# A change to a kernel

A Trainium2 kernel in Tile for eight cores. Each change is traced through the code before it is run; then its result is given, and at the end why.

## The inputs

From the reference program:

~~~python
D_MODEL = 1024
BATCH = 1
SEQ = 1024
DEPTH = 1
DEC_BATCH = 1
DEC_SEQ = 1024
PAST_LEN = 128
N_META = 16
GRID_W = 64
HEAD_DIM = 64
N_Q_HEADS = 8
N_KV_HEADS = 2
ATTN_WIDTH = N_Q_HEADS * HEAD_DIM
KV_WIDTH = N_KV_HEADS * HEAD_DIM
LRU_WIDTH = D_MODEL - ATTN_WIDTH
LRU_BLOCKS = 8
LRU_BLOCK_W = LRU_WIDTH // LRU_BLOCKS
IN_WIDTH = ATTN_WIDTH + 2 * KV_WIDTH + 2 * LRU_WIDTH
CONV_W = 4
CONV_LEFT = 2
LRU_C = 8.0
ROPE_AXIS_DIM = HEAD_DIM // 2
ROPE_THETA = 10000.0
Q_BLOCK = 128
FFN_HIDDEN = -(-8 * D_MODEL // (3 * 256)) * 256
EPS = 1e-6
kernel_name = "hymba_griffin_axial_gqa_encoder"
_drawn_inputs = setup_float32
def setup_float32(seed: int = 0) -> dict:
    key = jax.random.key(0)
    ks = jax.random.split(key, 24)
    f32 = jnp.float32
    nrm = lambda k, shape, scale: scale * jax.random.normal(k, shape, f32)
    gain = lambda k, shape: 1.0 + 0.02 * jax.random.normal(k, shape, f32)
    u = jax.random.uniform(ks[14], (DEPTH, 2, LRU_WIDTH), f32, minval=0.9, maxval=0.999)
    s = u ** (1.0 / LRU_C)
    lru_lam = jnp.log(s) - jnp.log1p(-s)
    return {
        "x_prompt": jax.random.normal(ks[0], (BATCH, SEQ, D_MODEL), f32),
        "x_sample": jax.random.normal(ks[1], (DEC_BATCH, DEC_SEQ, D_MODEL), f32),
        "meta_tokens": nrm(ks[2], (N_META, D_MODEL), 1.0),
        "norm_mix_g": gain(ks[3], (DEPTH, D_MODEL)),
        "w_in": nrm(ks[4], (DEPTH, D_MODEL, IN_WIDTH), D_MODEL ** -0.5),
        "q_norm_g": gain(ks[5], (DEPTH, HEAD_DIM)),
        "k_norm_g": gain(ks[6], (DEPTH, HEAD_DIM)),
        "conv_w": nrm(ks[7], (DEPTH, CONV_W, LRU_WIDTH), CONV_W ** -0.5),
        "conv_b": nrm(ks[8], (DEPTH, LRU_WIDTH), 0.01),
        "lru_w_a": nrm(ks[9], (DEPTH, 2, LRU_BLOCKS, LRU_BLOCK_W, LRU_BLOCK_W), LRU_BLOCK_W ** -0.5),
        "lru_b_a": nrm(ks[10], (DEPTH, 2, LRU_WIDTH), 0.01),
        "lru_w_x": nrm(ks[11], (DEPTH, 2, LRU_BLOCKS, LRU_BLOCK_W, LRU_BLOCK_W), LRU_BLOCK_W ** -0.5),
        "lru_b_x": nrm(ks[12], (DEPTH, 2, LRU_WIDTH), 0.01),
        "lru_lam": lru_lam,
        "attn_out_g": gain(ks[15], (DEPTH, ATTN_WIDTH)),
        "lru_out_g": gain(ks[16], (DEPTH, LRU_WIDTH)),
        "w_out": nrm(ks[17], (DEPTH, D_MODEL, D_MODEL), D_MODEL ** -0.5),
        "norm_ffn_g": gain(ks[18], (DEPTH, D_MODEL)),
        "w_gate_up": nrm(ks[19], (DEPTH, D_MODEL, 2 * FFN_HIDDEN), D_MODEL ** -0.5),
        "w_down": nrm(ks[20], (DEPTH, FFN_HIDDEN, D_MODEL), FFN_HIDDEN ** -0.5),
        "final_norm_g": gain(ks[21], (D_MODEL,)),
    }
def setup_float32(seed=0):
    import zlib
    import numpy as np
    out = dict(_drawn_inputs(seed))
    spreads = {}
    factors = {'q_norm_g': 4.66,
     'k_norm_g': 4.675,
     'lru_b_a': 21.95,
     'lru_b_x': 8.0,
     'attn_out_g': 14.993,
     'lru_out_g': 15.025,
     'norm_ffn_g': 5.18,
     'final_norm_g': 7.489}
    for name, (base, spread) in spreads.items():
        noise = np.random.default_rng([zlib.crc32(name.encode()), seed]).standard_normal(out[name].shape)
        drawn = base * np.exp(spread * noise) if base else spread * noise
        out[name] = __import__('jax').numpy.asarray(drawn.astype(out[name].dtype))
    for name, factor in factors.items():
        out[name] = (out[name] * factor).astype(out[name].dtype)
    return out
def setup_inputs():
    return {k: jnp.asarray(v).astype(jnp.bfloat16) for k, v in setup_float32(0).items()}
~~~

## The kernel

This version passes the check below. Parts that the changes do not touch are left out, as marked.

~~~python
import numpy as np
import concourse.bass as bass
from concourse import mybir
from concourse.libnrt import ArmIdentity
from concourse.replica_groups import get_dma_mask_from_physical
F32 = mybir.dt.float32
BF = mybir.dt.bfloat16
ACT = mybir.ActivationFunctionType
ALU = mybir.AluOpType
AX = mybir.AxisListType
EPS = 1e-6
D = 1024
# ... lines 13 to 17 left out
DEPTH = 3
# ... lines 19 to 21 left out
def _core_table():
# ... lines 23 to 26 left out
    ra = row[:, None] * freqs
# ... lines 28 to 37 left out
def kernel(tc, ins, outs):
    nc = tc.nc
    V, S, G, T, SY = nc.vector, nc.scalar, nc.gpsimd, nc.tensor, nc.sync
# ... lines 41 to 51 left out
    with es:
        cst = es.enter_context(tc.sbuf_pool(name="cst", bufs=1))
        wp = es.enter_context(tc.sbuf_pool(name="wp", bufs=1))
        keep = es.enter_context(tc.sbuf_pool(name="keep", bufs=1))
        pp = es.enter_context(tc.psum_pool(name="pp", bufs=1))
        def ps(tag, shape, dt=F32, name="ps"):
            return pp.tile(shape, dt, name=name, tag=tag, bufs={"A": 2, "B": 2, "M": 1, "O": 1, "F": 2}[tag])
        x_sb = keep.tile([128, 3, D], BF, name="x_sb")
        tab = cst.tile([128, TW], F32, name="tab")
        idf = cst.tile([128, 128], F32, name="idf")
        idb = cst.tile([128, 128], BF, name="idb")
# ... lines 63 to 67 left out
        S.dma_start(out=idf[:], in_=ident_d[:, :])
        S.dma_start(out=prow0[:], in_=ins["norm_mix_g"][0, :].rearrange("(k p) -> k p", p=128))
# ... lines 70 to 80 left out
        wring = []
        def dep(i, j):
            tc.add_manual_dep(i.ins, j.ins.name, mybir.DependencyInfo(mybir.DependencyClass.Sync, mybir.DependencyReason.DATA), reason="order")
        def wload(name, src, pool=None):
            t = wp.tile([128, 8, 256], BF, name=name, tag="w", bufs=NW) if pool is None else pool.tile([128, 8, 256], BF, name=name, tag="w2", bufs=NW2)
            i = SY.dma_start(out=t[:] if src.shape[1] == 8 else t[:].rearrange("p (k h) n -> p k (h n)", k=2), in_=src)
            wring.append(i)
            if len(wring) > DEPTH:
                dep(i, wring[-1 - DEPTH])
            return t
# ... lines 91 to 94 left out
        SY.dma_start(out=x_sb[0:16, 2, :], in_=ins["meta_tokens"][:, :])
        SY.dma_start(out=x_sb[16:17, 2, :], in_=xs[0][0, 0:1, :])
        SY.dma_start(out=x_sb[17:18, 2, :], in_=xs[1][0, 0:1, :])
        SY.dma_start(out=tab[:], in_=table[bass.ds(base, 128), :])
        SY.dma_start(out=gk[:], in_=ins["k_norm_g"][0, :].partition_broadcast(128))
        load_win(3)
        load_win(4)
        SY.dma_start(out=gq[:], in_=ins["q_norm_g"][0, :].partition_broadcast(128))
# ... lines 103 to 118 left out
        gusrc = ins["w_gate_up"][0].rearrange("(k p) (two n) -> p k two n", p=128, two=2)
# ... lines 120 to 123 left out
        wk = es.enter_context(tc.sbuf_pool(name="wk", bufs=1))
        was = contextlib.ExitStack()
        wa = was.enter_context(tc.sbuf_pool(name="wa", bufs=1))
        onesf = cst.tile([128, 128], F32, name="onesf")
# ... lines 128 to 131 left out
        warm = cst.tile([128, 1], F32, name="warm")
# ... lines 133 to 135 left out
        gffn, gao, glo = prm2[:, 0:8], prm2[:, 8:12], prm2[:, 12:16]
# ... lines 137 to 149 left out
        qT = [keep.tile([128, 8, 128], BF, name="qT%d" % s) for s in range(2)]
# ... lines 151 to 157 left out
        gl = wk.tile([128, 4, 256], BF, name="gl")
        glg = wk.tile([128, 4, 256], BF, name="glg")
# ... lines 160 to 163 left out
        ra = cst.tile([128, 2], F32, name="ra")
        rl = cst.tile([128, 2], F32, name="rl")
# ... lines 166 to 186 left out
        S.activation(out=warm[:], in_=onesf[:, 0:1], func=ACT.Exp)
        def pe_warm(n, tag="O", src=None):
            pw = ps(tag, [128, 512], name="pw")
            for _ in range(n):
                r = glg[:, 0:2, :] if src is None else src
                T.matmul(pw[:], lhsT=r.rearrange("p a b -> p (a b)")[:, 0:128] if src is None else idb[:], rhs=r, start=True, stop=True, skip_group_check=True)
        pe_warm(5)
        V.tensor_copy(out=idb[:], in_=idf[:])
        def xtr(s):
            n = 128 if s < 2 else NE
            pt = ps("A", [128, 8, 128], BF, name="xtp")
# ... lines 198 to 207 left out
        p0 = ps("M", [128, 8], BF, name="p0")
        T.transpose(p0[:, 0:8], prow0[:], idb[0:8, 0:8])
        V.tensor_copy(out=gmix[:], in_=p0[:, 0:8])
        def pkm(s):
            n = 128 if s < 2 else NE
            pk = ps("B" if s < 2 else "F", [128, 256], name="pk")
# ... lines 214 to 227 left out
        p1 = ps("M", [128, 44], BF, name="p1")
        T.transpose(p1[:], prow1[:], idb[0:44, 0:44])
# ... lines 230 to 233 left out
        V.tensor_copy(out=prm[:], in_=p1[:])
        V.scalar_tensor_tensor(out=e1[:], in0=lam, scalar=-1.0, in1=lam, op0=ALU.mult, op1=ALU.max)
        S.activation(out=e1[:], in_=e1[:], func=ACT.Exp, scale=-1.0)
        S.activation(out=e1[:], in_=e1[:], func=ACT.Ln, bias=onesf[:, 0:1])
        pe_warm(3)
# ... lines 239 to 250 left out
        for a in range(8):
            S.activation(out=dcv[:, a, :], in_=idb[:], func=ACT.Copy, scale=prm[:, a:a + 1])
        kev(0, pk0)
        kev(1, pk1)
        def plm(c):
            pl = ps("A", [128, TT], name="pl")
            for k in range(8):
                T.matmul(pl[:], lhsT=win[3 + c // 2][:, k, (c % 2) * 128:(c % 2) * 128 + 128], rhs=xT[:, k, :], start=(k == 0), stop=(k == 7))
# ... lines 259 to 271 left out
        def kchain(lo, hi):
            c0, c1, g = lo * 64, hi * 64, hi - lo
            V.tensor_tensor(out=ksq[:, c0:c1], in0=kf[:, c0:c1], in1=kf[:, c0:c1], op=ALU.mult)
            V.tensor_reduce(out=kss[:, lo:hi], in_=ksq[:, c0:c1].rearrange("p (a d) -> p a d", d=64), axis=AX.X, op=ALU.add)
# ... lines 276 to 278 left out
            if lo == 0:
# ... lines 280 to 282 left out
                V.tensor_tensor(out=kt1[:, c0:c1], in0=kt1[:, c0:c1], in1=kt2[:, c0:c1], op=ALU.add)
# ... lines 284 to 286 left out
            yield
# ... lines 288 to 292 left out
        pkt = ps("O", [128, 4, 128], BF, name="pkt")
        for a in range(4):
            T.transpose(pkt[:, a, :], krot[:, a, :], idb[:])
        kdone = V.tensor_copy(out=kv_mine[:, 0:512], in_=pkt[:].rearrange("p a t -> p (a t)"))
        dep(wring[-2], kdone)
        with tc.collective(replica_groups=GROUPS, shared_outs=[kv_all[:]], sems=1) as cc:
            i0 = cc.remote_dma_broadcast_einops(kv_all[:], kv_mine[:], remote_sem=cc.sems[0], repeat="R p f -> S p R f")
            cc.wait_inc(cc.sems[0], i0, acquire=[kv_all[:]])
        rtab(gq, CQ[:], SQ[:])
        prb = ps("M", [128, TT], name="prb")
        T.matmul(prb[:], lhsT=onesf[:], rhs=diag[:], start=True, stop=True)
        S.copy(out=Rb[:], in_=prb[:])
        for a in range(8, 16):
            S.activation(out=dcv[:, a, :], in_=idb[:], func=ACT.Copy, scale=prm[:, a:a + 1])
        S.activation(out=warm[:], in_=onesf[:, 0:1], func=ACT.Exp)
# ... lines 308 to 316 left out
        V.tensor_scalar(out=emt[:], in0=ext[:, :, 14:16], scalar1=is0, scalar2=None, op0=ALU.mult)
        V.tensor_scalar(out=epv[:, :, 0:4], in0=ext[:, :, 18:22], scalar1=not0, scalar2=None, op0=ALU.mult)
        def slab_rest(s, E):
            E.tensor_copy(out=slab[s][:, :, 2:18], in_=ext[:, :, 0:16])
            E.tensor_copy(out=slab[s][:, :, 18:19], in_=ext[:, :, 16 + s:17 + s])
            E.tensor_tensor(out=slab[s][:, :, 19:21], in0=epv[:, :, 2 * s:2 * s + 2], in1=emt[:], op=ALU.add)
            E.tensor_scalar(out=slab[s][:, :, 149:150], in0=ext[:, :, 22 + s:23 + s], scalar1=not7, scalar2=None, op0=ALU.mult)
        slab_rest(0, V)
        slab_rest(1, G)
        kmc = kchain(4, 6)
        next(kmc)
        wo = [load_k2("wo%d" % c, ins["w_out"][0, c * 256:(c + 1) * 256, :]) for c in range(4)]
        gu = [load_gu(j) for j in range(6)]
        def kmeta():
            pkm2 = ps("M", [128, 2, 16], BF, name="pkm")
            for a in range(2):
                T.transpose(pkm2[:, a, :], krot[0:16, 4 + a, :], idb[0:16, 0:16])
            V.tensor_copy(out=kT_m[:], in_=pkm2[:])
        QS = [{}, {}]
        def q_proj(s):
            pq = ps("O" if s == 0 else "F", [128, 512], name="pq")
            for k in range(8):
                for c in range(2):
                    T.matmul(pq[:, c * 256:(c + 1) * 256], lhsT=xT[:, k, s * 128:(s + 1) * 128], rhs=win[c][:, k, :], start=(k == 0 and c == 0), stop=(k == 7), skip_group_check=True)
            t1 = wa.tile([128, 8, 64], F32, name="qt1_%d" % s, tag="qs", bufs=4)
            t2 = wa.tile([128, 8, 64], F32, name="qt2_%d" % s, tag="qs", bufs=4)
            qn = wa.tile([128, 8, 64], F32, name="qn%d" % s, tag="qs", bufs=4)
            qrot = wa.tile([128, 8, 128], BF, name="qrot%d" % s, tag="qrot")
            qss = wa.tile([128, 8], F32, name="qss%d" % s)
            G.memset(qrot[:, :, 64:65], 0.0)
            p8 = pq[:].rearrange("p (h d) -> p h d", h=8)
            S.activation(out=t1[:], in_=p8, func=ACT.Square, scale=rx[:, s:s + 1])
            QS[s] = (t1, t2, qn, qrot, qss, p8)
        def q_stat(s):
            t1, t2, qn, qrot, qss, p8 = QS[s]
            V.tensor_reduce(out=qss[:], in_=t1[:], axis=AX.X, op=ALU.add)
            rsqrt(qss[:], qss[:], 1.0 / 64, 8)
            G.tensor_scalar(out=qss[:], in0=qss[:], scalar1=rx[:, s:s + 1], scalar2=None, op0=ALU.mult)
        def q_norm(s):
            t1, t2, qn, qrot, qss, p8 = QS[s]
            V.tensor_tensor(out=qn[:], in0=p8, in1=qss[:].unsqueeze(2).to_broadcast([128, 8, 64]), op=ALU.mult)
        def q_rope(s, E, E2):
            t1, t2, qn, qrot, qss, p8 = QS[s]
            q4 = qn[:].rearrange("p h (a e i) -> p h a e i", a=2, e=2)
            t4 = t2[:].rearrange("p h (a e i) -> p h a e i", a=2, e=2)
            s4 = SQ[:].rearrange("p (a e i) -> p a e i", a=2, e=2)
            E2.tensor_tensor(out=t1[:], in0=qn[:], in1=CQ[:].unsqueeze(1).to_broadcast([128, 8, 64]), op=ALU.mult)
            for hh in range(2):
                E.tensor_tensor(out=t4[:, :, :, hh, :], in0=q4[:, :, :, 1 - hh, :], in1=s4[:, :, hh, :].unsqueeze(1).to_broadcast([128, 8, 2, 16]), op=ALU.mult)
            E.tensor_tensor(out=t1[:], in0=t1[:], in1=t2[:], op=ALU.add)
            E.tensor_copy(out=qrot[:, :, 0:64], in_=t1[:])
            E2.tensor_tensor(out=qrot[:, :, 65:128], in0=t1[:, :, 0:63], in1=qrot[:, :, 0:63], op=ALU.subtract)
        def q_tr(s, tag="M"):
            qrot = QS[s][3]
            pqt = ps(tag, [128, 8, 128], BF, name="pqt")
            for hd in range(8):
                T.transpose(pqt[:, hd, :], qrot[:, hd, :], idb[:])
            if s:
                return lambda: V.tensor_copy(out=qT[s][:], in_=pqt[:])
            V.tensor_copy(out=qT[s][:], in_=pqt[:])
# ... lines 377 to 379 left out
        def lru_alloc(s):
            w = wa if s == 0 else wk
            L[s].update(
                cc=w.tile([128, 4, 147], BF, name="cc%d" % s),
                tr=(wk.tile([128, 4, 147], F32, name="tr_f", tag="hf", bufs=2), wk.tile([128, 4, 128], F32, name="tr_b", tag="hb", bufs=2)),
# ... lines 385 to 390 left out
                recv=keep.tile([128, 8, 16], F32, name="recv%d" % s))
            G.memset(L[s]["ta"][:], 0.0)
            G.memset(L[s]["tu"][:], 0.0)
        def conv(s, cp):
            pc = ps("F", [128, 2, 147], name="pc")
            for ci in range(2):
                c = cp * 2 + ci
                for j in range(4):
                    T.matmul(pc[:, ci, :], lhsT=dcv[:, j * 4 + c, :], rhs=slab[s][:, c, j:j + 147], start=(j == 0), stop=(j == 3), skip_group_check=True)
            for ci in range(2):
                c = cp * 2 + ci
                if s:
                    S.activation(out=L[s]["cc"][:, c, :], in_=pc[:, ci, :], func=ACT.Identity, bias=prm[:, 16 + c:17 + c])
                    continue
                V.tensor_scalar(out=L[s]["cc"][:, c, :], in0=pc[:, ci, :], scalar1=prm[:, 16 + c:17 + c], scalar2=None, op0=ALU.add)
        def gates(s, c, d, tag="F"):
            X = L[s]
            n, o = ((147, 0), (128, 19))[d]
            pgt = ps(tag, [128, 2, 147], name="pgt")
            for gi in range(2):
                T.matmul(pgt[:, gi, 0:n], lhsT=wbd[:, gi, d * 4 + c, :], rhs=X["cc"][:, c, o:147], start=True, stop=True, skip_group_check=True)
            for gi in range(2):
                bias = hba[:, gi * 8 + d * 4 + c:gi * 8 + d * 4 + c + 1]
                dst = (X["tr"], X["ti"])[gi][d][:, c, :]
                kw = dict(accum_out=X["sumt"][:, 4 * d + c:4 * d + c + 1]) if gi == 0 else {}
                S.activation(out=dst, in_=pgt[:, gi, 0:n], func=ACT.Tanh, bias=bias, scale=0.5, **kw)
        def lru_a(s, d):
            X = L[s]
            n = (147, 128)[d]
            for c in range(4):
                S.activation(out=X["a"][d][:, c, 0:n], in_=X["tr"][d][:, c, :], func=ACT.Exp, bias=sh[:, 4 * d + c:4 * d + c + 1], scale=sh[:, 4 * d + c:4 * d + c + 1])
        def lru_ac(s, d, c):
            X = L[s]
            n = (147, 128)[d]
            S.activation(out=X["a"][d][:, c, 0:n], in_=X["tr"][d][:, c, :], func=ACT.Exp, bias=sh[:, 4 * d + c:4 * d + c + 1], scale=sh[:, 4 * d + c:4 * d + c + 1])
        def lru_sum(s):
            X = L[s]
            V.tensor_reduce(out=X["msum"][:], in_=X["tr"][0][:, :, 0:19], axis=AX.X, op=ALU.add)
            V.tensor_tensor(out=X["sumt"][:, 0:4], in0=X["sumt"][:, 0:4], in1=X["msum"][:], op=ALU.subtract)
            V.tensor_tensor(out=X["sumt"][:], in0=X["sumt"][:], in1=sh[:], op=ALU.mult)
            V.tensor_tensor(out=X["sumt"][:], in0=X["sumt"][:], in1=s64[:], op=ALU.add)
            S.activation(out=X["pay"][:, 0:8], in_=X["sumt"][:], func=ACT.Exp)
        def lru_ti(s, d):
            X = L[s]
            n = (147, 128)[d]
            V.tensor_scalar(out=X["ti"][d][:], in0=X["ti"][d][:], scalar1=1.0, scalar2=None, op0=ALU.add)
            V.tensor_tensor(out=X["ti"][d][:], in0=X["ti"][d][:], in1=X["cc"][:, :, 147 - n:147], op=ALU.mult)
        def lru_om_a(s, d):
            X = L[s]
            n = (147, 128)[d]
            a = X["a"][d]
            om = wk.tile([128, 4, 147], F32, name="om", tag="om", bufs=2)
            V.scalar_tensor_tensor(out=om[:, :, 0:n], in0=a[:, :, 0:n], scalar=-1.0, in1=a[:, :, 0:n], op0=ALU.mult, op1=ALU.mult)
            V.tensor_scalar(out=om[:, :, 0:n], in0=om[:, :, 0:n], scalar1=1.0, scalar2=0.0, op0=ALU.add, op1=ALU.max)
            return om
        def lru_om_b(s, d, om):
            n = (147, 128)[d]
            mu = wk.tile([128, 4, 147], BF, name="mu", tag="mu", bufs=2)
            S.activation(out=mu[:, :, 0:n], in_=om[:, :, 0:n], func=ACT.Sqrt)
            L[s]["mu%d" % d] = mu
        def lru_scan(s, d):
            X = L[s]
            n = (147, 128)[d]
            a, u = X["a"][d], X["u"][d]
            if d == 0:
                G.memset(a[:, :, 0:1], 0.0)
                G.memset(a[:, :, 18:19], 0.0)
            else:
                G.memset(a[:, :, 128:129], 0.0)
            V.tensor_tensor(out=u[:, :, 0:n], in0=X["mu%d" % d][:, :, 0:n], in1=X["ti"][d][:], op=ALU.mult)
            if d == 0:
                V.memset(u[:, :, 18:19], 0.0)
                h_f = wk.tile([128, 4, 147], F32, name="h_f", tag="hf", bufs=2)
                V.tensor_tensor_scan(flat(h_f), flat(a), flat(u), 0.0, ALU.mult, ALU.add)
                V.tensor_copy(out=X["pay"][:, 8:12], in_=h_f[:, :, 146])
                V.tensor_copy(out=X["tu"][:, 0, :, 0], in_=h_f[:, :, 15])
            else:
                G.memset(u[:, :, 128:129], 0.0)
                h_b = wk.tile([128, 4, 129], F32, name="h_b", tag="hb", bufs=2)
                V.tensor_tensor_scan(flat(h_b)[:, ::-1], flat(a)[:, ::-1], flat(u)[:, ::-1], 0.0, ALU.mult, ALU.add)
                V.tensor_copy(out=X["pay"][:, 12:16], in_=h_b[:, :, 0])
        def lru_send(s):
            X = L[s]
            with tc.collective(replica_groups=GROUPS, shared_outs=[X["recv"][:]], sems=1) as cc:
                i0 = cc.remote_dma_broadcast_einops(X["recv"][:], X["pay"][:], remote_sem=cc.sems[0], repeat="R p f -> S p R f")
                cc.wait_inc(cc.sems[0], i0, acquire=[X["recv"][:]])
        def lru_fold(s):
            X = L[s]
            ta, tu = X["ta"], X["tu"]
            tf = wk.tile([128, 2, 4, 9], F32, name="tf%d" % s)
            rv = X["recv"][:].rearrange("p r (w d c) -> p r w d c", w=2, d=2)
            for d in range(2):
                for w, dst in ((0, ta), (1, tu)):
                    src = rv[:, :, w, d, :] if d == 0 else rv[:, ::-1, w, d, :]
                    V.tensor_copy(out=dst[:, d, :, 1:9], in_=src.rearrange("p r c -> p c r"))
            V.tensor_tensor_scan(tf[:].rearrange("p d c j -> p (d c j)"), ta[:].rearrange("p d c j -> p (d c j)"), tu[:].rearrange("p d c j -> p (d c j)"), 0.0, ALU.mult, ALU.add)
            sel = wk.tile([128, 2, 4, 8], F32, name="sel%d" % s)
            V.tensor_tensor(out=sel[:], in0=tf[:, :, :, 0:8], in1=tab[:, 132:148].rearrange("p (d j) -> p d j", d=2).unsqueeze(2).to_broadcast([128, 2, 4, 8]), op=ALU.mult)
            cy = wk.tile([128, 2, 4], F32, name="cy%d" % s)
            V.tensor_reduce(out=cy[:], in_=sel[:], axis=AX.X, op=ALU.add)
            V.tensor_copy(out=X["u"][0][:, :, 18], in_=cy[:, 0, :])
            V.tensor_copy(out=X["u"][1][:, :, 128], in_=cy[:, 1, :])
        def lru_scan2(s, d):
            X = L[s]
            a, u = X["a"][d], X["u"][d]
            g = wk.tile([128, 4, (147, 129)[d]], BF, name="g_%d%d" % (d, s), tag="g_%d" % d)
            sl = slice(None) if d == 0 else slice(None, None, -1)
            V.tensor_tensor_scan(flat(g)[:, sl], flat(a)[:, sl], flat(u)[:, sl], 0.0, ALU.mult, ALU.add)
            X["g%d" % d] = g
        def lru_y(s):
            X = L[s]
            g_f, g_b = X["g0"], X["g1"]
            y = wk.tile([128, 4, 128], BF, name="y%d" % s, tag="y")
            ts = slice(s * 128, s * 128 + 128)
            V.tensor_tensor(out=g_b[:, :, 0:128], in0=g_f[:, :, 19:147], in1=g_b[:, :, 0:128], op=ALU.add)
            V.tensor_tensor(out=y[:], in0=g_b[:, :, 0:128], in1=gl[:, :, ts], op=ALU.mult)
            V.tensor_tensor(out=yg[:, s], in0=g_b[:, :, 0:128], in1=glg[:, :, ts], op=ALU.mult)
            V.tensor_tensor(out=y[:], in0=y[:], in1=y[:], op=ALU.mult)
            X["y"] = y
        def lru_rl(s):
            pss = ps("M", [128, 1], name="pss")
            for c in range(4):
                T.matmul(pss[:], lhsT=L[s]["y"][:, c, :], rhs=onesb[:], start=(c == 0), stop=(c == 3))
            V.tensor_scalar(out=rl[:, s:s + 1], in0=pss[:], scalar1=0.25 / 512, scalar2=EPS, op0=ALU.mult, op1=ALU.add)
            G.tensor_tensor(out=rl[:, s:s + 1], in0=rl[:, s:s + 1], in1=mhalf[:, 0:1], op=ALU.pow)
            G.tensor_scalar(out=rl[:, s:s + 1], in0=rl[:, s:s + 1], scalar1=0.5, scalar2=None, op0=ALU.mult)
        AT = [{}, {}]
        def att_alloc(s):
            AT[s] = dict(mx=wk.tile([128, 8, 2], F32, name="mx%d" % s), mxm=wk.tile([128, 8], F32, name="mxm%d" % s),
                         mz=wk.tile([128, 8, 65], BF, name="mz%d" % s, tag="mz"), onat=wk.tile([128, 512], BF, name="onat", tag="onat"))
            G.memset(AT[s]["mz"][:], 0.0)
        def att_meta(s):
            pm = ps("M", [128, 8, 16], name="pmeta")
            for hd in range(8):
                T.matmul(pm[:, hd, :], lhsT=qT[s][:, hd, :], rhs=kT_m[:, hd // 4, :], start=(hd == 0), stop=True, skip_group_check=True)
            return lambda: V.tensor_reduce(out=AT[s]["mxm"][:], in_=pm[:], axis=AX.X, op=ALU.max, negate=True)
        def att_nat(s, hd, half):
            kc = (s * 2 + hd // 4) * 128
            pn = ps("A", [128, 512], name="pn")
# ... lines 530 to 543 stand in the diff
            n = 128 if t else 16
            pst = ps("B", [128, 512], name="pst")
            lk = kv_all[:, t - 1, kc:kc + 128] if t else kT_m[:, v, :]
            T.matmul(pst[0:n, :], lhsT=lk, rhs=qT[s][:, 4 * v:4 * v + 4, :].rearrange("p h t -> p (h t)"), start=True, stop=True)
            pT = wk.tile([128, 512], BF, name="pT", tag="pT", bufs=4)
            S.activation(out=pT[0:n, :], in_=pst[0:n, :], func=ACT.Exp, scale=0.125)
            return pT
        def att_pv(s, v, t, pT):
            n = 128 if t else 16
            vc = 512 + (s * 2 + v) * 65
            vv = kv_all[:, t - 1, vc:vc + 65] if t else V_m[:, v, :]
            if t == 0:
                AT[s][v] = ps("O", [128, 4, 65], name="po")
            for hd in range(4):
                T.matmul(AT[s][v][:, hd, :], lhsT=pT[0:n, hd * 128:(hd + 1) * 128], rhs=vv, start=(t == 0 and hd == 0), stop=(t == 8), skip_group_check=True)
        def att_o(s, v):
            X = AT[s]
            po = X[v]
            rs = wk.tile([128, 4], F32, name="rs", tag="rs", bufs=2)
            V.reciprocal(out=rs[:], in_=po[:, :, 64])
            V.tensor_tensor(out=X["onat"][:, v * 256:(v + 1) * 256].rearrange("p (h d) -> p h d", h=4), in0=po[:, :, 0:64], in1=rs[:].unsqueeze(2).to_broadcast([128, 4, 64]), op=ALU.mult)
        def att_tr(s, v):
            onat = AT[s]["onat"]
            vs = slice(v * 256, v * 256 + 256)
            S.activation(out=junk[:, vs], in_=onat[:, vs], func=ACT.Square, accum_out=ssa[:, s, v:v + 1])
            pot = ps("M", [128, 2, 128], BF, name="pot")
            for k in range(2):
                T.transpose(pot[:, k, :], onat[:, (2 * v + k) * 128:(2 * v + k + 1) * 128], idb[:])
            V.tensor_tensor(out=oT[:, 2 * v:2 * v + 2, s, :], in0=pot[:], in1=gao[:, 2 * v:2 * v + 2].unsqueeze(2).to_broadcast([128, 2, 128]), op=ALU.mult)
        def att_ra(s):
            V.tensor_tensor(out=ra[:, s:s + 1], in0=ssa[:, s, 0:1], in1=ssa[:, s, 1:2], op=ALU.add)
            rsqrt(ra[:, s:s + 1], ra[:, s:s + 1], 1.0 / 512, 1)
        def wo_mm(s, part, half):
            hs = slice(half * 512, half * 512 + 512)
            po = ps("AB"[part], [128, 512], name="p_o")
# ... lines 579 to 586 stand in the diff
            V.tensor_tensor(out=rf[:, s:s + 1], in0=ssh[:, s, 0:1], in1=ssh[:, s, 1:2], op=ALU.add)
            rsqrt(rf[:, s:s + 1], rf[:, s:s + 1], 1.0 / D, 1)
        def ffn_in_b(s):
            x2 = wk.tile([128, D], BF, name="x2", tag="x2")
            pt = ps("M", [128, 8, 128], BF, name="x2p")
            for hf in range(2):
                V.tensor_scalar(out=x2[:, hf * 512:hf * 512 + 512], in0=h[:, s, hf * 512:hf * 512 + 512], scalar1=rf[:, s:s + 1], scalar2=None, op0=ALU.mult)
                for k in range(4 * hf, 4 * hf + 4):
                    T.transpose(pt[:, k, :], x2[:, k * 128:(k + 1) * 128], idb[:])
            for hf in range(2):
                V.tensor_tensor(out=x2T[:, s, 4 * hf:4 * hf + 4], in0=pt[:, 4 * hf:4 * hf + 4, :], in1=gffn[:, 4 * hf:4 * hf + 4].unsqueeze(2).to_broadcast([128, 4, 128]), op=ALU.mult)
        def nstep(pend, nat, s):
            if pend:
                pend.pop(0)()
            if nat:
                pend.append(att_nat(s, *nat.pop(0)))
        lru_alloc(0)
        lru_alloc(1)
        q_proj(0)
        conv(0, 0)
        q_stat(0)
        conv(0, 1)
        V.tensor_scalar(out=hba[:], in0=prm[:, 20:36], scalar1=0.5, scalar2=None, op0=ALU.mult)
        V.tensor_scalar(out=e2[:], in0=lam, scalar1=-1.0, scalar2=0.0, op0=ALU.mult, op1=ALU.max)
        V.tensor_tensor(out=e1[:], in0=e1[:], in1=e2[:], op=ALU.add)
        V.tensor_scalar(out=sh[:], in0=e1[:], scalar1=-4.0, scalar2=None, op0=ALU.mult)
        V.tensor_scalar(out=s64[:], in0=sh[:], scalar1=128.0, scalar2=None, op0=ALU.mult)
        for _ in kmc:
            pass
        p2 = ps("M", [128, 16], BF, name="p2")
        T.transpose(p2[:], prow2[:], idb[0:16, 0:16])
        V.tensor_copy(out=prm2[:], in_=p2[:])
        def gate_gen():
            for c in range(4):
                pg = ps("B", [128, 256], name="pg")
                for k in range(8):
                    T.matmul(pg[:], lhsT=win[5 + c // 2][:, k, (c % 2) * 128:(c % 2) * 128 + 128], rhs=xT[:, k, 0:256], start=(k == 0), stop=(k == 7))
                gx = wa.tile([128, 256], BF, name="gx%d" % c, tag="gx", bufs=4)
                V.tensor_tensor(out=gx[:], in0=pg[:], in1=Rb[:, 0:256], op=ALU.mult)
                GX.append(gx)
                yield
        GX = []
        gg = gate_gen()
        idx = 0
        for d in range(2):
            for c in range(4):
                gates(0, c, d)
                if idx == 0:
                    q_norm(0)
# ... lines 636 to 642 stand in the diff
        q_tr(0)
        lru_a(0, 0)
        lru_a(0, 1)
# ... lines 646 to 654 stand in the diff
            for t in range(9):
                pts[t] = att_st(s, v, t)
                if t >= 2:
                    att_pv(s, v, t - 2, pts.pop(t - 2))
                hook(t)
# ... lines 660 to 730 stand in the diff
        dn = [load_k2("dn%d" % j, ins["w_down"][0, j * 256:(j + 1) * 256, :]) for j in range(11)]
        actT = [keep.tile([128, 22, 128], BF, name="actT0", tag="actT")]
        def gu_group(s, j, pf, i, two, w):
            for k in range(8):
                T.matmul(pf[:, i, two, :], lhsT=w[two][:, k, i * 128:i * 128 + 128], rhs=x2T[:, s, k, :], start=(k == 0), stop=(k == 7), skip_group_check=True)
        def gu_fin(s, j, pf, pool):
            th = pool.tile([128, 2, 128], F32, name="th", tag="th", bufs=2)
            tg = pool.tile([128, 2, 128], F32, name="tg", tag="tg", bufs=2)
            S.activation(out=th[:], in_=pf[:, :, 0, :], func=ACT.Tanh, scale=0.5)
            def fin():
                V.scalar_tensor_tensor(out=tg[:], in0=th[:], scalar=1.0, in1=pf[:, :, 0, :], op0=ALU.add, op1=ALU.mult)
                V.tensor_tensor(out=actT[s][:, 2 * j:2 * j + 2, :], in0=tg[:], in1=pf[:, :, 1, :], op=ALU.mult)
            return fin
        def filler():
            s = 1
            order = [(hd, hf) for hd in range(8) for hf in range(2)]
# ... lines 747 to 756 stand in the diff
                    c, d = seq.pop(0)
# ... lines 758 to 770 stand in the diff
            def hk0(t):
                if t == 0:
                    lru_ti(s, 1)
                else:
                    nstep(fs, order, s)
# ... lines 776 to 789 stand in the diff
                    lru_scan(s, 0)
                if t == 3:
                    lru_scan(s, 1)
                    lru_send(s)
                if t == 5:
                    att_tr(s, 0)
            yield from att_loop(s, 1, hk1)
            yield
            att_o(s, 1)
            yield
            lru_fold(s)
            att_tr(s, 1)
            att_ra(s)
            yield
            a = wo_mm(s, 0, 0)
            lru_scan2(s, 0)
            yield
            a()
            a = wo_mm(s, 0, 1)
            yield
            a()
            lru_scan2(s, 1)
            yield
            lru_y(s)
            yield
            yield
            lru_rl(s)
            a = wo_mm(s, 1, 0)
            yield
            a()
            a = wo_mm(s, 1, 1)
            yield
            a()
# ... lines 823 to 840 stand in the diff
                i = q if s == 0 else f1order[q // 2] * 2 + q % 2
                for half in range(2):
                    T.matmul(pd[half][:], lhsT=actT[s][:, i, :], rhs=dn[i // 2][:, (i % 2) * 4 + half * 2:(i % 2) * 4 + half * 2 + 2, :], start=(q == 0), stop=(q == 21))
                if q % 2 == 1:
                    between()
            return pd
        gfin = wp2.tile([128, D], BF, name="gfin")
        SY.dma_start(out=gfin[:], in_=ins["final_norm_g"][:].partition_broadcast(128))
        dpool = es.enter_context(tc.tile_pool(name="yd", bufs=1, space=bass.MemoryType.DRAM))
        arms = {a.logical: a for a in (ArmIdentity(k, n=128) for k in range(128))}
        def fin_math(s, pd):
            hh = [slice(half * 512, half * 512 + 512) for half in range(2)]
            for half in range(2):
                V.scalar_tensor_tensor(out=h[:, s, hh[half]], in0=pd[half][:], scalar=0.5, in1=h[:, s, hh[half]], op0=ALU.mult, op1=ALU.add)
                S.activation(out=junk[:, hh[half]], in_=h[:, s, hh[half]], func=ACT.Square, accum_out=ssf[:, s, half:half + 1])
            V.tensor_tensor(out=h[:, s, hh[0]], in0=h[:, s, hh[0]], in1=gfin[:, hh[0]], op=ALU.mult)
            V.tensor_tensor(out=rfin[:, s:s + 1], in0=ssf[:, s, 0:1], in1=ssf[:, s, 1:2], op=ALU.add)
            rsqrt(rfin[:, s:s + 1], rfin[:, s:s + 1], 1.0 / D, 1)
            V.tensor_tensor(out=h[:, s, hh[1]], in0=h[:, s, hh[1]], in1=gfin[:, hh[1]], op=ALU.mult)
            ym[s] = wp2.tile([128, D], BF, name="ym%d" % s, tag="ym", bufs=2)
            V.tensor_scalar(out=ym[s][:], in0=h[:, s, :], scalar1=rfin[:, s:s + 1], scalar2=None, op0=ALU.mult)
        def fin_send(s):
# ... lines 863 to 874 left out
            with tc.If(pid == 0):
                SY.dma_start(out=outs[s][0, 128:1024, :], in_=yd[128:1024, :])
                S.dma_start(out=outs[s][0, 0:128, :], in_=ym[s][:])
        def tail():
            s = 1
            hh = [slice(half * 512, half * 512 + 512) for half in range(2)]
            pd = [ps("A", [128, 512], name="pd1") for _ in range(2)]
            pay = [wp2.tile([128, 514], BF, name="pay_%d" % half) for half in range(2)]
            own = wp2.tile([128, D], BF, name="ym1", tag="ym", bufs=2)
            hg = [wk.tile([128, 512], F32, name="hg%d" % half, tag="om", bufs=2) for half in range(2)]
            got = [keep.tile([128, 8, 514], BF, name="got1", tag="kv"), [wp.tile([128, 8, 256], BF, name="got0_%d" % i, tag="w", bufs=NW) for i in range(2)]]
# ... lines 886 to 899 left out
            for half in range(2):
                for q in range(22):
                    i = f1order[q // 2] * 2 + q % 2
                    T.matmul(pd[half][:], lhsT=actT[s][:, i, :], rhs=dn[i // 2][:, (i % 2) * 4 + half * 2:(i % 2) * 4 + half * 2 + 2, :], start=(q == 0), stop=(q == 21))
                V.scalar_tensor_tensor(out=h[:, s, hh[half]], in0=pd[half][:], scalar=0.5, in1=h[:, s, hh[half]], op0=ALU.mult, op1=ALU.add)
                S.activation(out=junk[:, hh[half]], in_=h[:, s, hh[half]], func=ACT.Square, accum_out=ssf[:, s, half:half + 1])
                if half:
                    V.tensor_tensor(out=hg[1][:], in0=h[:, s, hh[1]], in1=gfin[:, hh[1]], op=ALU.mult)
                    V.tensor_tensor(out=rfin[:, s:s + 1], in0=ssf[:, s, 0:1], in1=ssf[:, s, 1:2], op=ALU.add)
# ... lines 909 to 917 left out
                    V.tensor_copy(out=pay[0][:, 0:512], in_=hg[0][:])
                    send(0, [t[:] for t in got[1]])
            with tc.If(pid == 0):
                o3 = outs[s][0, :, :].rearrange("(r p) d -> p r d", p=128)
                S.dma_start(out=outs[s][0, 0:128, :], in_=own[:])
                SY.dma_start(out=o3[:, 1:8, 512:1024], in_=got[0][:, 1:8, 0:512])
                rr = wp2.tile([128, 8], F32, name="rr")
                V.tensor_tensor(out=rr[:, 1:8], in0=got[0][:, 1:8, 512], in1=got[0][:, 1:8, 513], op=ALU.add)
                for r in range(1, 8):
                    V.tensor_scalar(out=g0[r // 4][:, r % 4, :], in0=g0[r // 4][:, r % 4, :], scalar1=rr[:, r:r + 1], scalar2=None, op0=ALU.mult)
                    if r == 3:
                        S.dma_start(out=o3[:, 1:4, 0:512], in_=g0[0][:, 1:4, :])
                SY.dma_start(out=o3[:, 4:8, 0:512], in_=g0[1])
        pd = down(0, None, None, lambda: next(fl, None))
        for _ in fl:
# ... lines 933 to 940 stand in the diff
        for jj in range(11):
            j = f1order[jj]
            pf = ps("BF"[jj % 2], [128, 2, 2, 128], name="pf1")
            for i in range(2):
# ... lines 945 to 951 stand in the diff
~~~

## The check

Each version is built for the chip and then run in the instruction-level simulator with its race detector on. The run must end, and the outputs must be finite and agree with the reference within bounds. A version can fail by a data race, a semaphore race, a deadlock, NaN or inf, wrong values, a read of memory that it has not written, or a refusal by the build. The simulator fills memory that was never written with NaN and refuses most reads of bytes that still belong to an earlier tile. Tile gives a tile its slot at its first write; tiles of one tag take their slots in the order in which the code first writes them, while other ready work may be reordered; a deadlock over slots is found when the kernel is built. The race detector takes semaphore waits and drains, with what follows from them, as order. Queue order serves between TensorE's matmuls and transposes, except in the row-tile case below; on another engine it does not order a compute instruction's write after an earlier compute instruction's read, whatever the distance. It also counts as data races, when nothing orders them, two engines on one PSUM bank and 32-partition quadrant, reads included; two matmuls from different row tiles of one tiling mode into one bank and quadrant; and two Pool instructions in which different Q7 cores both read or both write the same 16 partitions, the cores being counted from each operand's start partition. A wait on an engine's compute instruction covers its earlier compute instructions. Most reads of SBUF or PSUM bytes last written under another tensor's name are refused, padding included.

## Change 1, to the kernel above

~~~diff
--- before.py
+++ after.py
@@ -530,14 +530,18 @@
             T.matmul(pn[:], lhsT=qT[s][:, hd, :], rhs=kv_all[:, half * 4:half * 4 + 4, kc:kc + 128], start=True, stop=True)
             return lambda: V.tensor_reduce(out=AT[s]["mx"][:, hd, half:half + 1], in_=pn[:], axis=AX.X, op=ALU.max, negate=True)
         def att_mz(s, v):
+            att_mz_a(s, v)()
+        def att_mz_a(s, v):
             X = AT[s]
             hs = slice(4 * v, 4 * v + 4)
             V.tensor_tensor(out=X["mx"][:, hs, 0], in0=X["mx"][:, hs, 0], in1=X["mx"][:, hs, 1], op=ALU.min)
             V.tensor_tensor(out=X["mz"][:, hs, 64], in0=X["mx"][:, hs, 0], in1=X["mxm"][:, hs], op=ALU.min)
-            pmt = ps("M", [65, 4, 128], name="pmt")
-            for hd in range(4):
-                T.matmul(pmt[:, hd, :], lhsT=X["mz"][:, 4 * v + hd, :], rhs=idb[:], start=(hd == 0), stop=True, skip_group_check=True)
-            S.copy(out=qT[s][64:65, hs, :], in_=pmt[64:65, :, :])
+            def fin():
+                pmt = ps("M", [65, 4, 128], name="pmt")
+                for hd in range(4):
+                    T.matmul(pmt[:, hd, :], lhsT=X["mz"][:, 4 * v + hd, :], rhs=idb[:], start=(hd == 0), stop=True, skip_group_check=True)
+                S.copy(out=qT[s][64:65, hs, :], in_=pmt[64:65, :, :])
+            return fin
         def att_st(s, v, t):
             X = AT[s]
             kc = (s * 2 + v) * 128
@@ -579,8 +583,8 @@
             for k in range(4):
                 T.matmul(po[:], lhsT=yg[:, s, k, :] if part else oT[:, k, s, :], rhs=wo_ap(4 * part + k, half), start=(k == 0), stop=(k == 3))
             def fin():
-                V.scalar_tensor_tensor(out=h[:, s, hs], in0=po[:], scalar=(rl if part else ra)[:, s:s + 1], in1=(h if part else x_sb)[:, s, hs], op0=ALU.mult, op1=ALU.add)
-                if part:
+                V.scalar_tensor_tensor(out=h[:, s, hs], in0=po[:], scalar=(rl if part else ra)[:, s:s + 1], in1=(h if part == s else x_sb)[:, s, hs], op0=ALU.mult, op1=ALU.add)
+                if part == s:
                     S.activation(out=junk[:, hs], in_=h[:, s, hs], func=ACT.Square, accum_out=ssh[:, s, half:half + 1])
             return fin
         def ffn_in_a(s):
@@ -636,7 +640,7 @@
                     q_rope(0, V, G)
                 if idx == 1:
                     kmeta()
-                if idx > 3:
+                if idx in (4, 5):
                     next(gg)
                 idx += 1
         att_alloc(0)
@@ -646,9 +650,24 @@
         fm = att_meta(0)
         nat = [(hd, hf) for hd in range(8) for hf in range(2)]
         pend = [att_nat(0, *nat.pop(0)), att_nat(0, *nat.pop(0))]
+        next(gg)
+        next(gg)
         fm()
+        lru_ti(0, 0)
+        om0 = lru_om_a(0, 0)
+        lru_ti(0, 1)
+        om1 = lru_om_a(0, 1)
+        lru_sum(0)
+        lru_om_b(0, 0, om0)
+        lru_om_b(0, 1, om1)
+        for gx, c in zip(GX, range(4)):
+            S.activation(out=gl[:, c, :], in_=gx[:], func=ACT.Gelu_apprx_tanh)
+        S.activation(out=warm[:], in_=onesf[:, 0:1], func=ACT.Exp)
+        for c in range(4):
+            G.tensor_scalar(out=glg[:, c, :], in0=gl[:, c, :], scalar1=glo[:, c:c + 1], scalar2=None, op0=ALU.mult)
         while len(nat) > 6:
             nstep(pend, nat, 0)
+        q_proj(1)
         att_mz(0, 0)
         def att_loop(s, v, hook, wait=None):
             pts = {}
@@ -660,71 +679,59 @@
                 yield
             att_pv(s, v, 7, pts.pop(7))
             att_pv(s, v, 8, pts.pop(8))
-        OM = {}
         def hook0(t):
             if t == 0:
-                lru_ti(0, 0)
+                lru_scan(0, 0)
             if t == 1:
-                OM[0] = lru_om_a(0, 0)
-            if t == 2:
-                lru_ti(0, 1)
-                lru_sum(0)
-            if t == 3:
-                OM[1] = lru_om_a(0, 1)
-            if t > 3:
+                lru_scan(0, 1)
+                lru_send(0)
+            if t > 1:
                 nstep(pend, nat, 0)
+            if t == 5:
+                conv(1, 0)
         for _ in att_loop(0, 0, hook0):
             pass
+        nstep(pend, nat, 0)
+        gates(1, 0, 0, "B")
+        gates(1, 1, 0, "B")
         while pend:
             nstep(pend, nat, 0)
-        lru_om_b(0, 0, OM[0])
-        lru_om_b(0, 1, OM[1])
-        q_proj(1)
-        conv(1, 0)
-        for gx, c in zip(GX, range(4)):
-            S.activation(out=gl[:, c, :], in_=gx[:], func=ACT.Gelu_apprx_tanh)
         att_mz(0, 1)
-        S.activation(out=warm[:], in_=onesf[:, 0:1], func=ACT.Exp)
-        lru_scan(0, 0)
-        lru_scan(0, 1)
-        lru_send(0)
         att_o(0, 0)
-        pe_warm(4, "A", gl[:, 0:2, :])
         q_stat(1)
-        for c in range(4):
-            G.tensor_scalar(out=glg[:, c, :], in0=gl[:, c, :], scalar1=glo[:, c:c + 1], scalar2=None, op0=ALU.mult)
-        WO = []
         def hook1(t):
-            if t == 1:
+            if t == 2:
                 att_tr(0, 0)
+                lru_fold(0)
             if t == 3:
-                q_norm(1)
-                q_rope(1, G, G)
+                lru_scan2(0, 0)
             if t == 5:
-                lru_fold(0)
-                lru_scan2(0, 0)
+                lru_scan2(0, 1)
             if t == 7:
-                lru_scan2(0, 1)
+                lru_y(0)
         for _ in att_loop(0, 1, hook1):
             pass
+        lru_rl(0)
         att_o(0, 1)
-        lru_y(0)
-        conv(1, 1)
+        WO = [wo_mm(0, 1, 0), wo_mm(0, 1, 1)]
+        WO.pop(0)()
         att_tr(0, 1)
         att_ra(0)
-        lru_rl(0)
-        WO = [wo_mm(0, 0, 0), wo_mm(0, 0, 1), wo_mm(0, 1, 0), wo_mm(0, 1, 1)]
+        WO.pop(0)()
+        q_norm(1)
+        q_rope(1, G, G)
+        conv(1, 1)
+        WO = [wo_mm(0, 0, 0), wo_mm(0, 0, 1)]
         for f in WO:
             f()
-        gates(1, 0, 0, "B")
-        gates(1, 1, 0, "B")
-        qtr1 = q_tr(1, "O")
         att_alloc(1)
         ffn_in_a(0)
-        pe_warm(4, "F", gl[:, 0:2, :])
+        gates(1, 2, 0, "B")
+        gates(1, 3, 0, "B")
+        pe_warm(6, "F", h[:, 0, 0:256].bitcast(BF).rearrange("p (a b) -> p a b", a=2))
         x2T = keep.tile([128, 2, 8, 128], BF, name="x2T", tag="xT")
         ffn_in_b(0)
-        qtr1()
+        q_tr(1, "O")()
         was.close()
         wp2 = es.enter_context(tc.sbuf_pool(name="wp2", bufs=1, reuse_waits="tile"))
         gu += [load_gu(j, "", wp2) for j in range(6, 9)] + [load_gu(j) for j in range(9, 11)]
@@ -747,10 +754,9 @@
             fm = att_meta(s)
             fs = [att_nat(s, *order.pop(0)), att_nat(s, *order.pop(0))]
             om = {}
-            gates(s, 2, 0, "B")
             yield
             fm()
-            seq = [(3, 0), (0, 1), (1, 1), (2, 1), (3, 1)]
+            seq = [(0, 1), (1, 1), (2, 1), (3, 1)]
             for i in range(8):
                 nstep(fs, order, s)
                 if seq:
@@ -758,13 +764,12 @@
                     gates(s, c, d, "B")
                 else:
                     for c in (0, 1):
-                        lru_ac(s, (i - 5) // 2, 2 * ((i - 5) % 2) + c)
+                        lru_ac(s, (i - 4) // 2, 2 * ((i - 4) % 2) + c)
                 if i == 7:
-                    att_mz(s, 0)
+                    mzb = att_mz_a(s, 0)
                 yield
-            for c in (2, 3):
-                lru_ac(s, 1, c)
             lru_ti(s, 0)
+            mzb()
             yield
             om[0] = lru_om_a(s, 0)
             yield
@@ -776,14 +781,16 @@
             yield from att_loop(s, 0, hk0)
             while fs:
                 nstep(fs, order, s)
-            att_mz(s, 1)
-            yield
+            mzb = att_mz_a(s, 1)
             om[1] = lru_om_a(s, 1)
             lru_sum(s)
             yield
+            mzb()
             lru_om_b(s, 0, om[0])
             lru_om_b(s, 1, om[1])
+            yield
             att_o(s, 0)
+            yield
             yield
             def hk1(t):
                 if t == 1:
@@ -823,18 +830,22 @@
             ffn_in_a(s)
             yield
             yield
+            yield
             ffn_in_b(s)
             yield
         fl = filler()
+        gfs = []
         for j in range(11):
             pf = ps("F", [128, 2, 2, 128], name="pf")
             for i in range(2):
                 for two in range(2):
                     gu_group(0, j, pf, i, two, gu[j])
                     if i + two == 2:
-                        gf = gu_fin(0, j, pf, wk)
+                        gfs.append(gu_fin(0, j, pf, wk))
                     next(fl, None)
-            gf()
+                    if (i, two) == (0, 1) and gfs:
+                        gfs.pop(0)()
+        gfs.pop(0)()
         def down(s, pool, gfin, between=lambda: None):
             pd = [ps("A", [128, 512], name="pd") for _ in range(2)]
             for q in range(22):
@@ -933,8 +944,16 @@
             pass
         actT.append(keep.tile([128, 22, 128], BF, name="actT1", tag="actT"))
         gus = {j: gu[j] for j in range(11)}
-        rl_pools = [None, wp2, wp2, wp2, wp2, wp2, wp2, None, None, None, None, wp2]
-        for q in range(5, -1, -1):
+        gkv = keep.tile([128, 3, 8, 256], BF, name="gkv", tag="kv")
+        gus[5], gus[4] = [], []
+        for i, (q, two) in enumerate(((5, 0), (5, 1), (4, 0))):
+            ins_ = SY.dma_start(out=gkv[:, i], in_=gusrc[:, :, two, q * 256:(q + 1) * 256])
+            wring.append(ins_)
+            dep(ins_, wring[-1 - DEPTH])
+            gus[q].append(gkv[:, i])
+        gus[4].append(wload("gur4_1", gusrc[:, :, 1, 4 * 256:5 * 256], None))
+        rl_pools = [wp2] * 6 + [None] * 2
+        for q in range(3, -1, -1):
             gus[q] = [wload("gur%d_%d" % (q, two), gusrc[:, :, two, q * 256:(q + 1) * 256], rl_pools.pop(0)) for two in range(2)]
         f1order = [6, 7, 8, 9, 10, 5, 4, 3, 2, 1, 0]
         ym = [None, None]
@@ -945,7 +964,7 @@
                 for two in range(2):
                     gu_group(1, j, pf, i, two, gus[j])
             gu_fin(1, j, pf, wk)()
-            if jj == 8:
+            if jj == 4:
                 fin_math(0, pd)
         fin_send(0)
         tail()
~~~

### Trace

1. Hunks in order.
 - `att_mz` splits into vector part `att_mz_a` and deferred `fin` (tag M, `qT` row 64).
 - `wo_mm`: `part == s` selects `h` and the Square.
 - Gate stream: two `next(gg)` (tag B) move after `att_meta`.
 - `lru_ti/om/sum` and Gelu move before the first attention loop; `q_proj(1)` (tag F) moves up.
 - `hook0` takes scans, send and `conv(1,0)`; `gates(1,0..1,0)` follow; `hook1` takes fold, scan2 and y.
 - Output projection for stream 0: part 1 first, then part 0; `gates(1,2..3,0)` are added; `pe_warm` reads `h` through a bitcast; `q_tr(1)` moves.
 - Filler: `seq` shortened, `lru_ac` indices, `mzb`.
 - Gate/up loop: `gfs` defers `fin`.
 - Tail weights: `gkv` (tag kv), `rl_pools`; `fin_math` at `jj == 4`.

2. `att_mz`. Do the reduces for heads 0–3 precede it? `pend` starts with 2 and `nat` has 14. `while len(nat) > 6` makes 8 steps, so 8 reduces have run, which are heads 0–3 with both halves. `hook0` steps at t=2..8, seven reduces; the bare `nstep(pend, nat, 0)` is the eighth. All 16 precede `att_mz(0, 1)`. `pmt` is first written inside `fin`, so the single M bank is not held during the delay.

3. `wo_mm`. Stream 0 now runs `wo_mm(0, 1, …)` first. With part 1 and s 0, `in1` is `x_sb`, which writes `h`; part 0 then reads `h` and takes the Square. In the filler, s=1 runs part 0 on `x_sb`, then part 1 on `h`. `rl[0]` comes from `lru_rl(0)` before the first closure, and `ra[0]` from `att_ra(0)` before part 0. Both orders add each term once.

4. Gate stream. Two trips at idx 4 and 5 plus two later make four, matching `range(4)`; `GX` is full before the Gelu loop, and `gx` has 4 slots.

5. Moved LRU work. `lru_a(0, 0/1)` precedes `lru_om_a`; `lru_om_b` precedes `lru_scan` at t=0, 1; `lru_sum` writes `pay[:, 0:8]` and the scans write 8:16 before `lru_send(0)`. Tag `om` holds om0 and om1 in two slots, and `mu` likewise. Tag `hf` has first writes tr0, h_f0, tr1: tr1 takes tr0's slot, whose last readers (`lru_a`, `lru_sum`) are emitted earlier. Tag `hb` behaves the same way, tr_b1 coming only in the filler. The tags of `ti`, `a` and `u` lie in left-out lines.

6. F banks. Does `pq` of stream 1 starve F? It lives from `q_proj(1)` to `q_norm(1)`, one of two slots. `conv(1, 0)` uses the other and drains it in `S.activation`; `conv(1, 1)` comes after `q_norm(1)`. No third holder exists. `qrot1`'s memset waits on `q_tr(0)`, already emitted. Tag `qs`: t1_0, qn0, t2_0, t1_1 fill four slots; later tiles reuse stream 0's, which are finished with.

7. `hook1`. `lru_fold` at t=2 follows the send; scan2 runs at 3 and 5, y at 7; `lru_rl(0)` comes after the loop. `gl` and `glg` are written before the first loop. `att_o(0,0)` reads the O bank before the next `po` is written. `gates(1,0..1,0)` need only `cc` c=0, 1 from `conv(1,0)`; c=2, 3 follow `conv(1,1)`.

8. `pe_warm(6, "F", h[:, 0, 0:256].bitcast(BF).rearrange("p (a b) -> p a b", a=2))`. The declaration of `h` is left out, but `pw` has 512 columns and `rhs=r` must match, so 256 elements of `h` must become 512 bf16: `h` holds 4-byte floats. Are the bytes written? `f()` for part 0 wrote all of `h[:, 0]`, so the read is ordered and initialised.

9. What values does that view hold? Every second bf16 is the low 16 bits of an fp32. These come from `po*scalar + in1`, with an fp32 PSUM sum and an fp32 scalar, so the low bits are essentially arbitrary mantissa bits. A bf16 is inf or NaN where bits 7–14 are all ones, about 1 in 256. The view has 128 × 256 low halves, so about 128 non-finite values are expected. The earlier `src` was `gl[:, 0:2, :]`, real bf16 values, so this exposure is new.

10. Does the matmul keep them? `lhsT=idb[:]` is the identity; each output is a sum over 128 partitions, and 0 × inf or 0 × NaN is NaN, so one bad element spoils its whole column of `pw`. Of 256 low-half columns, roughly 1 − (255/256)^128 ≈ 40 %, about 100, become NaN. Does any line consume `pw`? None does: the next F tile is `pf`, whose groups begin with `start=(k == 0)`, which overwrites. The outputs stay clean, but NaN has appeared on the way, in the operand and in PSUM.

11. `q_tr(1, "O")()` precedes `was.close()`, and `qrot1` is read before that close.

12. Filler. `seq` has 4 entries for i=0..3; i=4..7 gives `lru_ac` (0,0–1), (0,2–3), (1,0–1), (1,2–3): all eight. `att_mz_a(s, 0)` at i=7 follows 8 reduces; `mzb()` precedes `att_loop(s, 0, hk0)`. `hk0` makes 8 more steps, so `att_mz_a(s, 1)` has its inputs, and its `mzb()` precedes the second loop.

13. `gfs`. `i + two == 2` holds only at (1,1). The pop at (0,1) of j+1 frees `pf` j before `pf` j+2 needs one of two F slots; `th` has two slots. The last pop after the loop finds one entry.

14. `gkv` needs 3·8·256·2 = 12288 B. `kv_all` has rows of 512 + 4·65 = 772 bf16, so 8·772·2 = 12352 B; tag kv holds it. The filler is drained first, so `kv_all`'s readers are emitted earlier. `gus[5]` and `gus[4]` get two entries each; q=3..0 takes 8 pools from 6 + 2. `fin_math` at `jj == 4` reads `pd`, complete by then. `got1` follows `gkv` in the tag after its last `gu_group`; its send handshake is in left-out lines.

15. Weighing: the counts, slots and orders examined close. The one fault found is step 9: fp32 bits read as bf16 almost certainly contain NaN and inf patterns, and the identity matmul spreads them through `pw`. This does not depend on schedule. It reaches no output, so the version would pass only if a non-finite value in a discarded bank goes unremarked. The expected first failure is a non-finite value met at that warm-up matmul.

Verdict before the run: it produces NaN or inf (chance of passing: 35 in 100).

### Result

The version produced NaN or inf.

~~~text
concourse.bass_interp.WorkerFailure: Worker process crashed during simulation: 1 (exit code 1), 2 (exit code 1), 3 (exit code 1), 4 (exit code 1), 5 (exit code 1), 6 (exit code 1), 7 (exit code 1), 8 (exit code 1)
Worker 1 raised bass_rust.NonfiniteError: h_196 has 138 nan elements, 0.2105712890625%
(The other workers' errors are in this exception's `raised`, and on stderr.)
~~~

## Trying a fix

Step 9 found it: the message's `h_196` is `h` in the bitcast `pe_warm` line. 138 NaNs at 0.2105712890625% mean 65536 elements, the view's 128 × 512 bf16. The source must be finite bf16 values; `gl[:, 0:2, :]` has that dtype and shape, and other `pe_warm` calls bitcast nothing.

~~~diff
--- before.py
+++ after.py
@@ -729,5 +729,5 @@
         gates(1, 2, 0, "B")
         gates(1, 3, 0, "B")
-        pe_warm(6, "F", h[:, 0, 0:256].bitcast(BF).rearrange("p (a b) -> p a b", a=2))
+        pe_warm(6, "F", gl[:, 0:2, :])
         x2T = keep.tile([128, 2, 8, 128], BF, name="x2T", tag="xT")
         ffn_in_b(0)
~~~

`gl` is written in full by the Gelu loop before the first attention loop and read again in `lru_y(1)`, so its bytes are live, finite bf16 here. The six matmuls keep their place in the code and their F bank, but no longer wait for `h`. No space is added. The risk is a second fault that the NaN hid, likely in left-out tags or in the `gkv` and `w` slot order near the tail; the printed counts close. Chance of passing: 82 in 100.

The patched version passed the check.

The pass confirms that this operand was the fault and that the rest of the change passes the check without it; the patched version was not run on a chip. The patch cures the fault: the six matmuls now read real bf16 values. No printed line reads their products, so it takes away what the check reports and mends no output. It gives up the wait for `h`, so they may start before `ffn_in_a(0)` has its input. The second fault feared in the `gkv` and `w` slot order did not show.

## Why change 1 failed

The message gives the error, the tensor `h_196` and its count of NaN elements, but neither the instruction nor a rule. The pass after this operand alone was changed shows that the check raises a `NonfiniteError` on NaN in a matmul's operand, although no printed line uses the product. Before the change these lines were protected by their operand, `gl[:, 0:2, :]`, bf16 values that the Gelu loop wrote. No printed line reads `pw`, so by the printed code no output of a chip would be harmed: only the checker objects.

The trace in hindsight. The forecast was right, and steps 8 and 9 decided it. Of the 65536 bf16 bit patterns 254 are NaN, so about 127 are expected among the 32768 low halves, near the count reported.

Step 10's spread of NaN through `pw` was not run to a report: the message names only the operand. Step 15's doubt is settled in part: a NaN in an operand is reported although no printed line uses the product, while the case of a NaN only in the discarded bank stays open.

Steps 5, 8 and 14 rest partly on left-out lines: the tags of `ti`, `a` and `u`, the declaration of `h`, and the send before `got1`. The percentage fits step 8's view, but 512 fp32 columns of `h` would count as many elements. The patched version, which changes this operand alone, tells the two apart. The trace named no second fault, and the pass shows none.

To carry over. When a dummy warm-up matmul takes a new operand, check that its bits are finite in the dtype it is read as: fp32 bitcast to bf16 exposes low mantissa halves, about 1 in 258 of them NaN, and this check objects even if the product is thrown away.
